# Attention software pipeline deepened by one step with a fourth probability buffer, and the spread constants moved to their own load

A Trainium2 kernel in raw Bass, reviewed for correctness before it was run.

## The reference

~~~python
import jax, jax.numpy as jnp
from jax import lax
import numpy as np
D_MODEL = 1024
BATCH = 1
SEQ = 512
DEPTH = 2
CHUNK = 64
HEAD_DIM = 64
ROPE_THETA = 10000.0
RMS_EPS = 1e-6
A_Q_HEADS = 8
A_KV_HEADS = 2
A_WINDOW = 128
A_WINDOW_CHUNKS = A_WINDOW // CHUNK
B_HEADS = 4
B_LEFT_CHUNKS = 8
REL_CLIP = 128
C_HEADS = 4
C_BLOCK = 128
D_FF = 2816
CONV_WIDTH = 3
A_Q = A_Q_HEADS * HEAD_DIM
A_KV = A_KV_HEADS * HEAD_DIM
B_HD = B_HEADS * HEAD_DIM
C_HD = C_HEADS * HEAD_DIM
IN_SPLITS = [A_Q, A_KV, A_KV, B_HD, B_HD, B_HD, C_HD, C_HD, C_HD, C_HEADS]
N_IN = sum(IN_SPLITS)
N_BRANCH = 3
kernel_name = "hybrid_gated_swa_chunkrel_fox_convglu"
def rmsnorm(x, g):
    xf = x.astype(jnp.float32)
    y = xf * lax.rsqrt(jnp.mean(xf * xf, axis=-1, keepdims=True) + RMS_EPS)
    return (y * g.astype(jnp.float32)).astype(x.dtype)
def rope(t, pos):
    d = t.shape[-1]
    inv = ROPE_THETA ** (-jnp.arange(0, d, 2, dtype=jnp.float32) / d)
    ang = pos[:, None] * inv[None, :]
    cos, sin = jnp.cos(ang)[:, None, :], jnp.sin(ang)[:, None, :]
    tf = t.astype(jnp.float32)
    t1, t2 = tf[..., : d // 2], tf[..., d // 2:]
    return jnp.concatenate([t1 * cos - t2 * sin, t2 * cos + t1 * sin], axis=-1).astype(t.dtype)
def chunk_band(t, n_prev):
    b, s, h, d = t.shape
    nc = s // CHUNK
    tc = t.reshape(b, nc, CHUNK, h, d)
    tp = jnp.pad(tc, ((0, 0), (n_prev, 0), (0, 0), (0, 0), (0, 0)))
    return jnp.concatenate([tp[:, j:j + nc] for j in range(n_prev + 1)], axis=2)
def band_valid(nc, n_prev):
    c = jnp.arange(nc)[:, None]
    kk = jnp.arange((n_prev + 1) * CHUNK)[None, :]
    return (c - n_prev + kk // CHUNK) >= 0
def swa_sink_attention(q, k, v, sinks):
    b, s, hq, d = q.shape
    nc = s // CHUNK
    g = hq // A_KV_HEADS
    n_prev = A_WINDOW_CHUNKS - 1
    qc = q.reshape(b, nc, CHUNK, A_KV_HEADS, g, d)
    kb, vb = chunk_band(k, n_prev), chunk_band(v, n_prev)
    logits = jnp.einsum('bnqhgd,bnkhd->bnhgqk', qc, kb).astype(jnp.float32) * (d ** -0.5)
    valid = band_valid(nc, n_prev)
    logits = jnp.where(valid[None, :, None, None, None, :], logits, -jnp.inf)
    sink = jnp.broadcast_to(sinks.astype(jnp.float32).reshape(1, 1, A_KV_HEADS, g, 1, 1),
                            logits.shape[:-1] + (1,))
    probs = jax.nn.softmax(jnp.concatenate([logits, sink], axis=-1), axis=-1)[..., :-1]
    out = jnp.einsum('bnhgqk,bnkhd->bnqhgd', probs.astype(v.dtype), vb)
    return out.reshape(b, s, hq * d)
def chunk_relpos_attention(q, k, v, rel_table):
    b, s, h, d = q.shape
    nc = s // CHUNK
    n_prev = B_LEFT_CHUNKS
    kw = (n_prev + 1) * CHUNK
    qc = q.reshape(b, nc, CHUNK, h, d)
    kb, vb = chunk_band(k, n_prev), chunk_band(v, n_prev)
    logits = jnp.einsum('bnqhd,bnkhd->bnhqk', qc, kb).astype(jnp.float32) * (d ** -0.5)
    rel = jnp.arange(CHUNK)[:, None] + n_prev * CHUNK - jnp.arange(kw)[None, :]
    idx = jnp.clip(rel, -REL_CLIP, REL_CLIP) + REL_CLIP
    bias = rel_table.astype(jnp.float32)[:, idx]
    logits = logits + bias[None, None]
    valid = band_valid(nc, n_prev)
    logits = jnp.where(valid[None, :, None, None, :], logits, -jnp.inf)
    probs = jax.nn.softmax(logits, axis=-1)
    out = jnp.einsum('bnhqk,bnkhd->bnqhd', probs.astype(v.dtype), vb)
    return out.reshape(b, s, h * d)
def forgetting_attention(q, k, v, log_f):
    b, s, h, d = q.shape
    nb = s // C_BLOCK
    F = jnp.cumsum(log_f, axis=1)
    Fk = F.transpose(0, 2, 1)
    qb = q.reshape(b, nb, C_BLOCK, h, d).transpose(1, 0, 2, 3, 4)
    Fqb = F.reshape(b, nb, C_BLOCK, h).transpose(1, 0, 3, 2)
    starts = jnp.arange(nb) * C_BLOCK
    key_pos = jnp.arange(s)
    def block(args):
        q_blk, Fq, t0 = args
        logits = jnp.einsum('bqhd,bshd->bhqs', q_blk, k).astype(jnp.float32) * (d ** -0.5)
        logits = logits + Fq[..., None] - Fk[:, :, None, :]
        qpos = t0 + jnp.arange(C_BLOCK)
        logits = jnp.where(key_pos[None, :] <= qpos[:, None], logits, -jnp.inf)
        p = jax.nn.softmax(logits, axis=-1)
        return jnp.einsum('bhqs,bshd->bqhd', p.astype(v.dtype), v)
    out = lax.map(block, (qb, Fqb, starts))
    return out.transpose(1, 0, 2, 3, 4).reshape(b, s, h * d)
def hybrid_mixer(xn, w_in, b_f, sinks, rel_table, w_gate, b_gate, w_br_a, w_br_b, w_br_c, w_out):
    b, s, _ = xn.shape
    u = xn @ w_in
    offs = [int(o) for o in np.cumsum(IN_SPLITS)[:-1]]
    qa, ka, va, qb, kb, vb, qc, kc, vc, fc = jnp.split(u, offs, axis=-1)
    pos = jnp.arange(s, dtype=jnp.float32)
    hd = HEAD_DIM
    qa = rope(qa.reshape(b, s, A_Q_HEADS, hd), pos)
    ka = rope(ka.reshape(b, s, A_KV_HEADS, hd), pos)
    ya = swa_sink_attention(qa, ka, va.reshape(b, s, A_KV_HEADS, hd), sinks)
    yb = chunk_relpos_attention(qb.reshape(b, s, B_HEADS, hd), kb.reshape(b, s, B_HEADS, hd),
                                vb.reshape(b, s, B_HEADS, hd), rel_table)
    log_f = jax.nn.log_sigmoid((fc + b_f).astype(jnp.float32))
    yc = forgetting_attention(qc.reshape(b, s, C_HEADS, hd), kc.reshape(b, s, C_HEADS, hd),
                              vc.reshape(b, s, C_HEADS, hd), log_f)
    gates = jax.nn.sigmoid(xn @ w_gate + b_gate).reshape(b, s, N_BRANCH, D_MODEL)
    merged = (gates[:, :, 0] * (ya @ w_br_a) + gates[:, :, 1] * (yb @ w_br_b)
              + gates[:, :, 2] * (yc @ w_br_c))
    return merged @ w_out
def conv_glu_ffn(xn, w_up, conv_w, conv_b, w_down):
    h = xn @ w_up
    s = h.shape[1]
    hp = jnp.pad(h, ((0, 0), (CONV_WIDTH - 1, 0), (0, 0)))
    hc = conv_b
    for j in range(CONV_WIDTH):
        hc = hc + hp[:, j:j + s] * conv_w[j]
    gate, up = jnp.split(hc, 2, axis=-1)
    return (jax.nn.silu(gate) * up) @ w_down
def setup_inputs(seed: int = 0) -> dict:
    key = jax.random.key(seed)
    ks = jax.random.split(key, 20)
    f32 = jnp.float32
    def nrm(k, shape, scale):
        return jax.random.normal(k, shape, f32) * scale
    L = DEPTH
    return {
        "x": nrm(ks[0], (BATCH, SEQ, D_MODEL), 1.0),
        "norm1_g": 1.0 + nrm(ks[1], (L, D_MODEL), 0.02),
        "w_in": nrm(ks[2], (L, D_MODEL, N_IN), D_MODEL ** -0.5),
        "b_f": 3.0 + nrm(ks[3], (L, C_HEADS), 0.5),
        "sinks": nrm(ks[4], (L, A_Q_HEADS), 0.5),
        "rel_bias": nrm(ks[5], (L, B_HEADS, 2 * REL_CLIP + 1), 0.1),
        "w_gate": nrm(ks[6], (L, D_MODEL, N_BRANCH * D_MODEL), D_MODEL ** -0.5),
        "b_gate": nrm(ks[7], (L, N_BRANCH * D_MODEL), 0.02),
        "w_br_a": nrm(ks[8], (L, A_Q, D_MODEL), A_Q ** -0.5),
        "w_br_b": nrm(ks[9], (L, B_HD, D_MODEL), B_HD ** -0.5),
        "w_br_c": nrm(ks[10], (L, C_HD, D_MODEL), C_HD ** -0.5),
        "w_out": nrm(ks[11], (L, D_MODEL, D_MODEL), D_MODEL ** -0.5),
        "norm2_g": 1.0 + nrm(ks[12], (L, D_MODEL), 0.02),
        "w_up": nrm(ks[13], (L, D_MODEL, 2 * D_FF), D_MODEL ** -0.5),
        "conv_w": nrm(ks[14], (L, CONV_WIDTH, 2 * D_FF), CONV_WIDTH ** -0.5),
        "conv_b": nrm(ks[15], (L, 2 * D_FF), 0.02),
        "w_down": nrm(ks[16], (L, D_FF, D_MODEL), D_FF ** -0.5),
        "final_g": 1.0 + nrm(ks[17], (D_MODEL,), 0.02),
    }
def reference(x, norm1_g, w_in, b_f, sinks, rel_bias, w_gate, b_gate, w_br_a, w_br_b, w_br_c,
              w_out, norm2_g, w_up, conv_w, conv_b, w_down, final_g):
    h = x
    for l in range(DEPTH):
        h = h + hybrid_mixer(rmsnorm(h, norm1_g[l]), w_in[l], b_f[l], sinks[l], rel_bias[l],
                             w_gate[l], b_gate[l], w_br_a[l], w_br_b[l], w_br_c[l], w_out[l])
        h = h + conv_glu_ffn(rmsnorm(h, norm2_g[l]), w_up[l], conv_w[l], conv_b[l], w_down[l])
    return rmsnorm(h, final_g)
_drawn_inputs = setup_inputs
def setup_inputs(seed=0):
    import zlib
    import numpy as np
    out = dict(_drawn_inputs(seed))
    spreads = {}
    factors = {'norm1_g': 5.404,
     'sinks': 8.0,
     'rel_bias': 6.722,
     'b_gate': 8.0,
     'norm2_g': 2.786,
     'final_g': 2.873}
    for name, (base, spread) in spreads.items():
        noise = np.random.default_rng([zlib.crc32(name.encode()), seed]).standard_normal(out[name].shape)
        drawn = base * np.exp(spread * noise) if base else spread * noise
        out[name] = __import__('jax').numpy.asarray(drawn.astype(out[name].dtype))
    for name, factor in factors.items():
        out[name] = (out[name] * factor).astype(out[name].dtype)
    return out
~~~

## The kernel before

This version passed the check below.

Parts that the change does not touch are left out, as marked.

~~~python
from contextlib import ExitStack
import concourse.bass as bass
import numpy as np
from concourse import mybir
F32 = mybir.dt.float32
F32R = mybir.dt.float32r
ACT = mybir.ActivationFunctionType
ALU = mybir.AluOpType
P = 128
L = 2
S = 512
D = 1024
C = D // P
T = S // P
HD = 64
Q_SCALE = HD ** -0.5
EPS = 1e-6
A_PAIRS, B_PAIRS, C_PAIRS = 4, 2, 2
PAIRS = A_PAIRS + B_PAIRS + C_PAIRS
REL_CLIP = 128
EXT = P + S
D_FF = 2816
FF = D_FF // P
HALVES = (12, 10)
NEG = -1e30
LOWEST = -3e38
RAW = 4
SPL = 2
SLOT = 8 * P
WIN = [("win", i) for i in range(18)]
GATES = [u for b in range(3) for p in range(C // 2)
         for u in (("gate", b, 2 * p), ("gate", b, 2 * p + 1), ("proj", b, p))]
WOUT = [("wout", m) for m in range(C)]
MIX = WIN + GATES + WOUT
NMIX = len(MIX)
NUP = 2 * FF
NDOWN = 2 * 2 * C
UNITS = NMIX + NUP + NDOWN
PROJ_K = (A_PAIRS, B_PAIRS, C_PAIRS)
PROJ_K0 = (0, A_PAIRS, A_PAIRS + B_PAIRS)
Q_WIN = {0: 0, 1: 1, 2: 2, 3: 3, 6: 4, 7: 5, 12: 6, 13: 7}
K_WIN = {4: 0, 8: 1, 9: 2, 14: 3, 15: 4}
V_WIN = {5: 0, 10: 1, 11: 2, 16: 3, 17: 4}
ROPE = [0, 1, 2, 3, 4]
V_AT = {7: 0, 12: 1, 13: 2, 18: 3, 19: 4}
AUG_AT = 15
REL_AT = 14
F_AT = 2
STEPS = [(p, t, s) for p in range(PAIRS) for t in range(T) for s in range(2)]
NSTEP = len(STEPS)
SPLIT_QK = [[("q", p, s, s) for s in range(2)] +
            [("k", max(0, p - 3), s, to) for s in range(2) for to in (s, 1 - s) if p == 0 or p >= A_PAIRS]
            for p in range(PAIRS)]
QK_AT = [sum(len(x) for x in SPLIT_QK[:p]) for p in range(PAIRS + 1)]
QK_UNIT = 6
FIRST_B = A_PAIRS * T * 2
FIRST_C = (A_PAIRS + B_PAIRS) * T * 2
def steps_per_unit():
    n = [0] * NMIX
    left = NSTEP + 3
    for u in range(NMIX):
        if u < 7:
            want = 0
        elif u < 18:
            want = 3
        elif u < 26:
            want = 2
        else:
            want = 1
        n[u] = min(want, left)
        left -= n[u]
    assert left == 0
    first = [sum(n[:u]) for u in range(NMIX)]
    return n, first
# ... lines 75 to 89 left out
AHEAD, INSIDE, GMIX = groups_of_mixer()
NBANK = 4
assert GMIX % NBANK == 0 and NMIX % SPL == 0 and NUP % RAW == 0 and NDOWN % RAW == 0
def const_array():
    i, j = np.arange(P)[:, None], np.arange(2 * P)[None, :]
    chunk = S // 8
    parts = {}
    parts["ident"] = np.eye(P)
    parts["mean"] = np.full((P, P), 1.0 / D)
    age = (i // chunk + 2) - j // chunk
    parts["mask_a"] = np.where((age == 0) | (age == 1), 0.0, NEG)
    parts["mask_b"] = np.where(j[:, :P] // chunk <= i // chunk, 0.0, NEG)
    parts["mask_c"] = np.concatenate([np.zeros((P, S - P)), np.where(j[:, :P] <= i, 0.0, NEG)], 1)
    spread = np.zeros((P, 2, 2, P))
    spread1 = np.zeros((P, 2))
    for f in range(4):
        for part in range(2):
            spread[f, 0, part, 32 * f + part] = 1.0
            spread[f, 1, part, 32 * f + 2 + part] = -1.0
            spread1[32 * f + 2 + part, 0] = spread1[32 * f + part, 1] = 1.0
    parts["spread"] = spread.reshape(P, 4 * P)
    parts["spread1"] = spread1
    parts["eps"] = np.full((P, 1), EPS)
    return np.concatenate([parts[n] for n in CONST_AT], 1).astype(np.float32)
CONST_AT, CONST_COLS = {}, 0
for _name, _n in (("ident", P), ("mean", P), ("mask_a", 2 * P), ("mask_b", P), ("mask_c", S), ("spread", 4 * P),
                  ("spread1", 2), ("eps", 1)):
    CONST_AT[_name] = (CONST_COLS, _n)
    CONST_COLS += _n
def rotary_table():
    inv = np.float32(10000.0) ** (-np.arange(0, HD, 2, dtype=np.float32) / np.float32(HD))
    ang = np.arange(S, dtype=np.float32)[None, :] * inv.astype(np.float32)[:, None]
    rows = np.tile(ang, (P // (HD // 2), 1)).astype(np.float64)
    return np.stack([np.cos(rows), np.sin(rows)], 1).astype(np.float32)
def qk_items(i):
    p, j = i // (2 * T) + 1, i % (2 * T) - 1
    return SPLIT_QK[p][j:j + 1] if p < PAIRS and j >= 0 else []
def width(step):
    p, t, _ = STEPS[step]
# ... lines 129 to 135 left out
def raw_dmas(n):
    if n < NMIX:
        u = MIX[n]
        return 2 if (u[0] == "win" and 0 < u[1] < 4) or (u[0] == "proj" and u[1] == 0) else 1
    return 1
RAW_PER_LAYER = [sum(raw_dmas(n) for n in range(UNITS) if raw_slot(n) == s) for s in range(RAW)]
RAW_AT_FFN = [sum(raw_dmas(n) for n in range(NMIX) if raw_slot(n) == s) for s in range(RAW)]
# ... lines 143 to 147 left out
def build(nc, A):
    with ExitStack() as ctx:
        def sb(name, shape, dt=F32):
            return ctx.enter_context(nc.sbuf_tensor(name, shape, dt))
        def ps(name):
            return ctx.enter_context(nc.psum_tensor(name, [P, S], F32))
        def sem(name):
            return ctx.enter_context(nc.semaphore(name))
# ... lines 156 to 162 left out
        v = sb("v", [P, 5, T, P])
        raw = sb("raw", [P, RAW, SLOT])
        whi = sb("whi", [P, SPL, SLOT], F32R)
        wlo = sb("wlo", [P, SPL, SLOT], F32R)
        rt = sb("rt", [P, S])
        tab = sb("tab", [P, 2, S])
        f_rows = sb("f_rows", [P, 2, S], F32R)
        spread = sb("spread", [4, 2, 2, P], F32R)
        rel = sb("rel", [P, 4, S])
        prob = [sb(f"prob{i}", [P, S]) for i in range(3)]
        probT = [sb(f"probT{i}", [P, S]) for i in range(2)]
        tmp = [sb(f"tmp{i}", [P, S]) for i in range(2)]
        consts = sb("consts", [P, CONST_COLS])
        def const(name):
            at, n = CONST_AT[name]
            return consts[:, at:at + n]
        ident, mean = const("ident"), const("mean")
        mask_a, mask_b, mask_c = const("mask_a"), const("mask_b"), const("mask_c")
        spread1, eps = const("spread1"), const("eps")
        gains = sb("gains", [P, (2 * L + 1) * C])
        conv = sb("conv", [P, L * 2 * FF * 4])
# ... lines 184 to 189 left out
        mx = sb("mx", [P, 4])
        nmx = sb("nmx", [P, 4])
        sums = sb("sums", [P, 4])
        sink_e = sb("sink_e", [P, 4])
        rsum = sb("rsum", [P, 4])
        hi_f = hg[:, 0].bitcast(F32)
        rel_ext = nc.dram_tensor("rel_ext", [L * 4, P, EXT], F32, kind="Internal").ap()
        x_in = q[:, :, :].rearrange("p c s -> p (c s)").rearrange("p (t d) -> p t d", t=T)
        out_st = x_in
        ext = k[0:8, 0:2, :].rearrange("p c s -> p (c s)")
        relr = k[0:8, 2, 0:2 * REL_CLIP + 1]
        sq = probT
        ssum = prob[2]
        f_lin, f_aux, f_min, f_cum = prob[0], prob[1], prob[2], probT[0]
        rot, vt = tmp
        q_st = [act2[:, p] for p in range(PAIRS)]
        f_part = [act2[0:4, PAIRS - 1, i, :] for i in range(2)]
        acc = [q[:, m, :] for m in range(6)] + [k[:, 0, :], v[:, 0].rearrange("p t d -> p (t d)")]
        MERGED_AT = [0, 1, 2, 3, 4, 5, 8, 9]
        def k_st(kc, s):
            return act2[:, PAIRS + 2 * (kc % 2) + s]
        HP = S + 2
# ... lines 212 to 215 left out
        bank = [ps(f"dense{i}") for i in range(NBANK)]
        bank_s = [ps("scores0"), ps("scores1")]
        bank_t = ps("turned")
        bank_y = ps("branch")
        raw_in = [sem(f"raw_in{i}") for i in range(RAW)]
        ident_in = sem("ident_in")
        gains_in = sem("gains_in")
        const_in = sem("const_in")
        x_in_s = [sem(f"x_in{i}") for i in range(4)]
        rel_in = sem("rel_in")
# ... lines 226 to 267 left out
        half_b = signal("half_b", 1)
        rel_m = signal("rel_m", 4)
        scores = signal("scores", NSTEP, 1)
        s_max = signal("s_max", NSTEP, 2)
        s_neg = signal("s_neg", NSTEP, 1)
        s_exp = signal("s_exp", NSTEP)
        s_tot = signal("s_tot", FIRST_B)
        s_rcp = signal("s_rcp", NSTEP)
        s_norm = signal("s_norm", NSTEP)
        turned = signal("turned", NSTEP, 3)
        p_t = signal("p_t", NSTEP, 1)
        pv = signal("pv", NSTEP, 2)
        y_hi = signal("y_hi", PAIRS)
        y_lo = signal("y_lo", PAIRS, 1)
        gate_x = signal("gate_x", 3 * C)
        gate_t = signal("gate_t", 3 * C, 1)
        prod = signal("prod", 2 * C)
        summed = signal("summed", 3 * C)
        m_hi = signal("m_hi", C)
# ... lines 287 to 296 left out
        glu_lo = signal("glu_lo", FF, 2)
        spread_r = sem("spread_r")
        y_fin = sem("y_fin")
        t_fin = sem("t_fin")
# ... lines 301 to 344 left out
        def _(sp):
# ... lines 346 to 413 left out
            def load_layer_head(l):
                wait_alone(sp, "sp", scores.sem, scores.at(l, -1))
                sp.dma_start(tab[:, :, :], A["rotary"]).then_inc(tab_in, 16)
                wait_alone(sp, "sp", wf_lo_s.sem, wf_lo_s.at(l, -1))
                sp.dma_start(wf[:, :, :], one(w_in[dsl(l, 1), :, :, 18 * P:18 * P + 4])).then_inc(wf_in, 16)
# ... lines 419 to 449 left out
            sp.wait_ge(stored, 2 * T * 16)
        @block.tensor
        def _(pe):
            mm = nc.tensor.matmul
            pe.sem_inc(used.sem, used.head)
            pe.sem_inc(turned.sem, turned.head)
            pe.sem_inc(pv.sem, pv.head)
            pe.sem_inc(scores.sem, scores.head)
            pe.sem_inc(v_turn.sem, v_turn.head)
            pe.wait_ge(ident_in, 16)
            for c in range(C):
                if c % 2 == 0:
                    pe.wait_ge(x_in_s[c // 2], 16)
                if c >= 4:
                    pe.wait_ge(h_new.sem, c - 3)
                for t in range(T):
                    last = nc.tensor.transpose(bank[c % 4][:, t * P:(t + 1) * P], x_in[:, t, c * P:(c + 1) * P],
                                               ident[:, :])
                last.then_inc(x_turned, 1)
            pe.wait_ge(const_in, 32)
            def split_mm(out, col, s, xhi, xlo, start, stop, m=P):
                a, b = whi[:, s, col:col + m], wlo[:, s, col:col + m]
                mm(out, a, xhi, start=start, stop=False)
                mm(out, a, xlo, start=False, stop=False)
                return mm(out, b, xhi, start=False, stop=stop)
            def bank_free(l, g):
                if g < NBANK:
                    pe.wait_ge(h_new.sem, h_new.at(l, g - NBANK))
                else:
                    sig, e = freed[g - NBANK]
                    pe.wait_ge(sig.sem, sig.at(l, e))
            def mean_squares(l, e):
                pe.wait_ge(ssum_done.sem, ssum_done.at(l, e * C - 1))
                mm(bank_t[:, :], mean, ssum[:, :], start=True, stop=True).then_inc(ms.sem, 1)
            def step_scores(l, i):
                p, t, s = STEPS[i]
# ... lines 486 to 489 left out
                forget = p >= A_PAIRS + B_PAIRS
                if s == 0 and t == 0:
                    pe.wait_ge(qk_lo.sem, qk_lo.at(l, QK_AT[p + 1] - 1))
                    if forget:
                        pe.wait_ge(aug.sem, aug.at(l, 1))
                b = bank_s[i % 2]
                n = max(w, 2 * P)
                a, kk = q_st[p][:, s, t * P:(t + 1) * P], k_st(kc, s)
# ... lines 498 to 501 left out
                    last = mm(b[:, 0:n], f_rows[f:f + 4, 0, t * P:(t + 1) * P], f_rows[f:f + 4, 1, 0:n],
                              start=False, stop=True)
                last.then_inc(scores.sem, 1)
            def step_turn(l, i):
                pe.wait_ge(s_norm.sem, s_norm.at(l, i))
                pe.wait_ge(p_t.sem, p_t.at(l, i - 1))
                if i == 0:
                    pe.wait_ge(v_done.sem, v_done.at(l, 0))
                for j in range(width(i) // P):
                    last = nc.tensor.transpose(bank_t[:, j * P:(j + 1) * P], prob[i % 3][:, j * P:(j + 1) * P],
                                               ident[:, :])
                last.then_inc(turned.sem, 1)
            def step_pv(l, i):
                p, t, s = STEPS[i]
                pe.wait_ge(p_t.sem, p_t.at(l, i))
                if (t, s) == (0, 0):
                    pe.wait_ge(y_lo.sem, y_lo.at(l, p - 1))
                vc = 0 if p < A_PAIRS else p - 3
                if (t, s) == (0, 0):
                    pe.wait_ge(v_done.sem, v_done.at(l, vc))
                nk = width(i) // P
                for j in range(nk):
                    last = mm(bank_y[s * HD:(s + 1) * HD, t * P:(t + 1) * P],
                              v[:, vc, t + 1 - nk + j, s * HD:(s + 1) * HD],
                              probT[i % 2][:, j * P:(j + 1) * P], start=j == 0, stop=j == nk - 1)
                last.then_inc(pv.sem, 1)
            def attention_step(l, i):
                if i < NSTEP:
                    step_scores(l, i)
                if 2 <= i < NSTEP + 2:
                    step_turn(l, i - 2)
                if 3 <= i:
                    step_pv(l, i - 3)
            def turn_v(l, c, out):
                pe.wait_ge(qkv.sem, qkv.at(l, [i for i in V_WIN if V_WIN[i] == c][0]))
                for t in range(T):
                    last = nc.tensor.transpose(out[:, t * P:(t + 1) * P], vt[:, t * P:(t + 1) * P], ident[:, :])
                return last
            def ahead(l, n):
                if n == F_AT:
                    pe.wait_ge(wf_lo_s.sem, wf_lo_s.at(l, 0))
                    pe.wait_ge(rms.sem, rms.at(l, 0))
                    for c in range(C):
                        mm(bank_t[0:4, :], wf_hi[:, c, :], hg[:, 0, c, :], start=c == 0, stop=False)
                        mm(bank_t[0:4, :], wf_hi[:, c, :], hg[:, 1, c, :], start=False, stop=False)
                        last = mm(bank_t[0:4, :], wf_lo[:, c, :], hg[:, 0, c, :], start=False, stop=c == C - 1)
                    last.then_inc(f_ps.sem, 1)
                if V_AT.get(n) == 0:
                    pe.wait_ge(f_x.sem, f_x.at(l, 0))
                    turn_v(l, 0, bank_t).then_inc(v_turn.sem, 1)
                for kind, c, g in AHEAD[n]:
                    bank_free(l, g)
# ... lines 554 to 556 left out
                    else:
                        pe.wait_ge(spread_r, 1)
                        pe.wait_ge(f_lo.sem, f_lo.at(l, 0))
                        mm(bank[g % 4][:, :], spread[:, c, 0, :], f_part[0], start=True, stop=False)
                        mm(bank[g % 4][:, :], spread[:, c, 1, :], f_part[1], start=False, stop=True).then_inc(group.sem, 1)
            def mixer_tiles(u):
                if u[0] in ("win", "gate"):
# ... lines 564 to 646 left out
            for i in range(2 * T):
# ... lines 648 to 652 left out
                for c in range(4):
                    last = nc.tensor.transpose(bank[i % 4][:, c * P:(c + 1) * P],
                                               h[:, 4 * half + c, t * P:(t + 1) * P], ident[:, :])
                last.then_inc(t_fin, 1)
        @block.scalar
        def _(act):
            fn = nc.scalar.activation
            act.sem_inc(p_t.sem, p_t.head)
            act.sem_inc(gate_t.sem, gate_t.head)
            def split_hi(l, n, s, r, arrived, cols):
                act.wait_ge(raw_in[r], arrived)
                act.wait_ge(used.sem, used.at(l, n - SPL))
                fn(whi[:, s, 0:cols], raw[:, r, 0:cols], ACT.Copy).then_inc(w_hi.sem, 1)
            def split_hi_mixer(l, n):
                split_hi(l, n, n % SPL, raw_slot(n), raw_value(l, n), unit_cols(MIX[n]))
            def split_hi_ffn(l, f, r, cols):
                split_hi(l, NMIX + f, r % SPL, r, raw_value_ffn(l, f, r), cols)
            def gained_hi(m, row, ready):
                act.wait_ge(h_new.sem, ready)
                fn(hg[:, 0, m, :], h[:, m, :], ACT.Copy, scale=gain(row, m)).then_inc(hg_hi.sem, 1)
            def square(m, ready, free_sq):
                act.wait_ge(h_new.sem, ready)
                if free_sq is not None:
                    act.wait_ge(ssum_done.sem, free_sq)
                fn(sq[m % 2][:, :], h[:, m, :], ACT.Square).then_inc(sq_done.sem, 1)
            def norm_chunk(l, e, m):
                row, ready = 2 * l + 1 + e, h_new.at(l, e * C + m)
                free_sq = ssum_done.at(l, e * C + m - 2) if m >= 2 else None
                if m < C - 1:
                    gained_hi(m, row, ready)
                square(m, ready, free_sq)
                if m == C - 1:
                    gained_hi(m, row, ready)
            def root(l, e):
                act.wait_ge(ms.sem, ms.at(l, e))
                fn(rt[:, :], bank_t[:, :], ACT.Sqrt, bias=eps).then_inc(rms.sem, 1)
            act.dma_start(ident, A["consts"][:, 0:P]).then_inc(ident_in, 16)
            act.dma_start(gains[:, :], A["gains"]).then_inc(gains_in, 16)
            act.dma_start(relr, A["rel_rev"]).then_inc(rel_in, 16)
            act.dma_start(consts[:, P:], A["consts"][:, P:]).then_inc(const_in, 16)
            act.dma_start(conv[:, :], A["conv"]).then_inc(const_in, 16)
            act.wait_ge(gains_in, 16)
            for c in range(C):
                gained_hi(c, 0, c + 1)
                square(c, c + 1, c - 1 if c >= 2 else None)
                if c == 1:
                    split_hi(0, 0, 0, 0, 16, SLOT)
            act.wait_ge(const_in, 32)
            fn(spread[:, :, :, :].rearrange("p c i n -> p (c i n)"), const("spread")[0:4, :], ACT.Copy).then_inc(spread_r, 1)
            def forget_abs(l):
                act.wait_ge(small_in, 16 * l + 16)
                act.wait_ge(f_x.sem, f_x.at(l, 0))
                fn(f_aux[0:4, :], f_lin[0:4, :], ACT.Abs, bias=small[0:4, 3 * C + 8:3 * C + 9]).then_inc(f_abs.sem, 1)
            def forget_exp(l):
                act.wait_ge(f_abs.sem, f_abs.at(l, 0))
                fn(f_aux[0:4, :], f_aux[0:4, :], ACT.Exp, scale=-1.0).then_inc(f_exp.sem, 1)
            def forget_log(l):
                act.wait_ge(f_exp.sem, f_exp.at(l, 0))
                fn(f_aux[0:4, :], f_aux[0:4, :], ACT.Ln, bias=1.0).then_inc(f_log.sem, 1)
            def forget_hi(l):
                act.wait_ge(f_sum.sem, f_sum.at(l, 0))
                fn(f_part[0], f_cum[0:4, :], ACT.Copy).then_inc(f_hi.sem, 1)
            def split_qk_hi(l, item):
                kind, c, s, to = item
# ... lines 717 to 719 left out
                if kind == "q":
                    fn(q_st[c][r, s, :], q[r, c, :], ACT.Copy).then_inc(qk_hi.sem, 1)
                else:
                    fn(k_st(c, s)[to * HD:(to + 1) * HD, 0, :], k[r, c, :], ACT.Copy).then_inc(qk_hi.sem, 1)
            def step_exp(l, i):
                p, _, s = STEPS[i]
                w, r = width(i), i % 4
                act.wait_ge(s_neg.sem, s_neg.at(l, i))
                if p < A_PAIRS:
                    head = p + A_PAIRS * s
                    fn(sink_e[:, r:r + 1], small[:, 3 * C + head:3 * C + head + 1], ACT.Exp, bias=nmx[:, r:r + 1])
                fn(prob[i % 3][:, 0:w], prob[i % 3][:, 0:w], ACT.Exp, bias=nmx[:, r:r + 1],
                   accum_out=sums[:, r:r + 1]).then_inc(s_exp.sem, 1)
            def step_copy(l, i):
                w = width(i)
                act.wait_ge(turned.sem, turned.at(l, i))
                act.wait_ge(pv.sem, pv.at(l, i - 2))
                fn(probT[i % 2][:, 0:w], bank_t[:, 0:w], ACT.Copy).then_inc(p_t.sem, 1)
            def branch_hi(l, p):
                act.wait_ge(pv.sem, pv.at(l, 8 * p + 7))
                fn(act2[:, p, 0, :], bank_y[:, :], ACT.Copy).then_inc(y_hi.sem, 1)
            def attention_step(l, i):
                if 2 <= i < NSTEP + 2:
                    step_copy(l, i - 2)
                if 3 <= i and (i - 3) % 8 == 7:
                    branch_hi(l, (i - 3) // 8)
                if i < NSTEP:
                    step_exp(l, i)
                for item in qk_items(i):
                    split_qk_hi(l, item)
            def rotate(l, n):
                g = INSIDE[n][0]
                act.wait_ge(used.sem, used.at(l, n))
                if n > 0:
                    act.wait_ge(qkv.sem, qkv.at(l, n - 1))
                scale = Q_SCALE if n in Q_WIN else 1.0
                for r in range(4):
                    src, sign = (r + 1, -scale) if r % 2 == 0 else (r - 1, scale)
                    last = fn(rot[32 * r:32 * r + 32, :], bank[g % 4][32 * src:32 * src + 32, :], ACT.Copy, scale=sign)
                last.then_inc(rotated.sem, 1)
            def merged_hi(l, m):
                act.wait_ge(summed.sem, summed.at(l, 2 * C + m))
                fn(act2[:, MERGED_AT[m], 0, :], acc[m], ACT.Copy, scale=0.5).then_inc(m_hi.sem, 1)
            def after(l, n):
                u = MIX[n]
                if u[0] == "win" and u[1] in ROPE:
                    rotate(l, n)
                if u[0] == "gate":
# ... lines 768 to 771 left out
                    t = tmp[u[2] % 2]
                    fn(t[:, :], t[:, :], ACT.Tanh, scale=0.5, bias=gate_b[:, e:e + 1]).then_inc(gate_t.sem, 1)
                if u[0] == "proj" and u[1] == 2:
                    for m in (2 * u[2], 2 * u[2] + 1):
                        merged_hi(l, m)
# ... lines 777 to 779 left out
            def conv_tap2(l, i, jj, pair):
                act.wait_ge(hp.sem, hp.at(l, 2 * pair + i))
                act.wait_ge(glu_lo.sem, glu_lo.at(l, pair - 2))
                fn(cv[i][jj], hpad[i][jj][:, 2:HP], ACT.Identity, scale=cpar(l, i * FF + pair, 2),
                   bias=cpar(l, i * FF + pair, 3)).then_inc(tap2.sem, 1)
            def up_pair(l, half, j, jj, before):
                f, pair = UP0[half] + 2 * j, PAIR0[half] + j
# ... lines 787 to 795 left out
            def gated(l, half, j, jj):
                pair = PAIR0[half] + j
                conv_tap2(l, 1, jj, pair)
                act.wait_ge(tap0.sem, tap0.at(l, 2 * pair))
                fn(th[jj], cv[0][jj], ACT.Tanh, scale=0.5).then_inc(tanh.sem, 1)
                act.wait_ge(glu.sem, glu.at(l, pair))
                fn(act2[:, dsl(j, 1), 0, :].rearrange("p c s -> p (c s)"), th[jj], ACT.Copy).then_inc(glu_hi.sem, 1)
            with act.Fori(0, L) as l:
                for n in range(NMIX):
# ... lines 805 to 808 left out
                    if n == 0:
                        act.wait_ge(wf_in, 16 * l + 16)
                        fn(wf_hi[:, :, :], wf[:, :, :], ACT.Copy).then_inc(wf_hi_s.sem, 1)
                        root(l, 0)
                    if n > 0:
# ... lines 814 to 851 left out
            act.wait_ge(ms.sem, ms.at(L, 0))
            fn(stat[:, 0, :], bank_t[:, 0:T], ACT.Sqrt, bias=eps).then_inc(rms.sem, 1)
            act.wait_ge(rrms_fin, 1)
            for i in range(1, 2 * T, 2):
                act.wait_ge(t_fin, i + 1)
                fn(out_st[:, i // 2, S:2 * S], bank[i % 4][:, :], ACT.Copy, scale=stat[:, 1, i // 2:i // 2 + 1]).then_inc(o_fin_a, 1)
        @block.vector
        def _(dve):
# ... lines 860 to 907 left out
            def forget_x(l):
                dve.wait_ge(f_ps.sem, f_ps.at(l, 0))
                ve.tensor_tensor(f_lin[0:4, :], bank_t[0:4, :], rt[0:4, :], ALU.mult).then_inc(f_x.sem, 1)
            def forget_sum(l):
                dve.wait_ge(f_abs.sem, f_abs.at(l, 0))
# ... lines 913 to 919 left out
            def mask_rel(l):
                dve.wait_ge(relrow_in, 64 * l + 64)
                for i in range(4):
                    ve.tensor_tensor(rel[:, i, S - P:S], rel[:, i, S - P:S], mask_b, ALU.add).then_inc(rel_m.sem, 1)
            def forget_lo(l):
                dve.wait_ge(f_hi.sem, f_hi.at(l, 0))
# ... lines 926 to 937 left out
            def step_max(l, i):
                p, t, s = STEPS[i]
                w, r = width(i), i % 4
                if i == FIRST_B:
                    dve.wait_ge(rel_m.sem, rel_m.at(l, 3))
                if p < A_PAIRS:
                    bias = mask_a[:, 2 * P - w:2 * P]
                elif p < A_PAIRS + B_PAIRS:
                    bias = rel[:, 2 * (p - A_PAIRS) + s, S - w:S]
                else:
                    bias = mask_c[:, S - w:S]
                dve.wait_ge(scores.sem, scores.at(l, i))
                wait_alone(dve, "dve", turned.sem, turned.at(l, i - 3))
                ve.tensor_tensor_reduce(out=prob[i % 3][:, 0:w], in0=bank_s[i % 2][:, 0:w], in1=bias, scale=1.0,
                                        scalar=LOWEST, op0=ALU.add, op1=ALU.max,
                                        accum_out=mx[:, r:r + 1]).then_inc(s_max.sem, 1)
                dve.wait_ge(s_max.sem, s_max.at(l, i))
                if p < A_PAIRS:
                    head = p + A_PAIRS * s
                    if i == 0:
                        dve.wait_ge(small_in, 16 * l + 16)
                    ve.tensor_scalar(nmx[:, r:r + 1], mx[:, r:r + 1], small[:, 3 * C + head:3 * C + head + 1], -1.0,
                                     ALU.max, ALU.mult).then_inc(s_neg.sem, 1)
                else:
                    ve.tensor_scalar(nmx[:, r:r + 1], mx[:, r:r + 1], -1.0, None, ALU.mult).then_inc(s_neg.sem, 1)
            def step_norm(l, i):
                p, _, _ = STEPS[i]
                w, r = width(i), i % 4
                dve.wait_ge(s_exp.sem, s_exp.at(l, i))
                if p < A_PAIRS:
                    ve.tensor_tensor(sums[:, r:r + 1], sums[:, r:r + 1], sink_e[:, r:r + 1], ALU.add).then_inc(s_tot.sem, 1)
                    dve.wait_ge(s_tot.sem, s_tot.at(l, i))
                ve.reciprocal(rsum[:, r:r + 1], sums[:, r:r + 1]).then_inc(s_rcp.sem, 1)
                dve.wait_ge(s_rcp.sem, s_rcp.at(l, i))
                ve.tensor_scalar(prob[i % 3][:, 0:w], prob[i % 3][:, 0:w], rsum[:, r:r + 1], None,
                                 ALU.mult).then_inc(s_norm.sem, 1)
            def branch_lo(l, p):
                dve.wait_ge(y_hi.sem, y_hi.at(l, p))
                ve.tensor_tensor(act2[:, p, 1, :], bank_y[:, :], act2[:, p, 0, :].bitcast(F32),
                                 ALU.subtract).then_inc(y_lo.sem, 1)
            def attention_step(l, i):
                if i < NSTEP:
                    step_max(l, i)
                if 1 <= i < NSTEP + 1:
                    step_norm(l, i - 1)
                if 3 <= i and (i - 3) % 8 == 7:
                    branch_lo(l, (i - 3) // 8)
                for item in qk_items(i - 1):
                    p = (i - 1) // (2 * T) + 1
                    split_qk_lo(l, QK_AT[p] + SPLIT_QK[p].index(item), item)
            def ahead(l, n):
                if n == F_AT:
                    forget_x(l)
                if V_AT.get(n) == 0:
                    dve.wait_ge(v_turn.sem, v_turn.at(l, 0))
                    ve.tensor_copy(v[:, 0].rearrange("p t d -> p (t d)"), bank_t[:, :]).then_inc(v_done.sem, 1)
                for kind, c, g in AHEAD[n]:
                    if kind == "v":
                        dve.wait_ge(v_turn.sem, v_turn.at(l, c))
                        ve.tensor_copy(v[:, c].rearrange("p t d -> p (t d)"), bank[g % 4][:, :]).then_inc(v_done.sem, 1)
                    else:
                        dve.wait_ge(group.sem, group.at(l, c))
                        ve.tensor_scalar(f_rows[:, c, :], bank[g % 4][:, :], spread1[:, c:c + 1], None,
                                         ALU.add).then_inc(aug.sem, 1)
            def after(l, n):
                u, g = MIX[n], INSIDE[n][0]
                b = bank[g % 4]
                if u[0] == "wout" and u[1] > 0:
                    norm_lo(l, u[1] - 1, u[1] - 1, 2 * l + 1)
                if u[0] != "proj":
                    dve.wait_ge(used.sem, used.at(l, n))
                if u[0] == "win":
                    i = u[1]
                    if i in ROPE:
                        scale = Q_SCALE if i in Q_WIN else 1.0
                        dst = q[:, Q_WIN[i], :] if i in Q_WIN else k[:, K_WIN[i], :]
                        dve.wait_ge(rotated.sem, rotated.at(l, i))
                        ve.scalar_tensor_tensor(out=dst, in0=b[:, :], scalar=scale, in1=tab[:, 0, :],
                                                op0=ALU.mult, op1=ALU.mult).then_inc(rope_cos.sem, 1)
                        ve.tensor_tensor(rot[:, :], rot[:, :], tab[:, 1, :], ALU.mult).then_inc(rope_sin.sem, 1)
# ... lines 1018 to 1087 left out
            def down_evac(l, half, u, m):
                if half == 1 and m > 0:
                    norm_lo(l, C + m - 1, m - 1, 2 * l + 2)
                dve.wait_ge(used.sem, used.at(l, NMIX + DOWN0[half] + u))
                ve.tensor_tensor(h[:, m, :], h[:, m, :], bank[m % NBANK][:, :],
                                 ALU.add).then_inc(h_new.sem if half else h_mid.sem, 1)
            def up_pair(l, half, j, jj, before, before2):
                f = UP0[half] + 2 * j
                if not (half == 0 and isinstance(j, int) and j == 0):
                    split_lo_ffn(l, f, 2 * jj, SLOT)
                if before2:
                    gated_lo(l, half, j - 2, jj)
                elif before and half == 0:
                    reciprocal_rms(l, 1)
                    ve.memset(pads[:, :, 0:2], 0.0).then_inc(pad0.sem, 1)
# ... lines 1103 to 1109 left out
                    down_evac(l, 0, 2 * C - 1, C - 1)
                split_lo_ffn(l, f + 1, 2 * jj + 1, SLOT)
                if before:
                    gated(l, half, j - 1, 1 - jj)
                if before or half == 1:
                    hp_evac(l, half, 0, j, jj)
            def halve_gate_bias(l):
                dve.wait_ge(small_in, 16 * l + 16)
                ve.tensor_scalar(gate_b[:, :], small[:, 0:3 * C], 0.5, None, ALU.mult).then_inc(half_b.sem, 1)
            dve.wait_ge(const_in, 32)
            with dve.Fori(0, L) as l:
                for n in range(NMIX):
                    if n + 1 < NMIX:
                        split_lo_mixer(l, n + 1)
                    else:
                        split_lo_ffn(l, 0, 0, SLOT)
                    if n == 0:
                        dve.wait_ge(wf_hi_s.sem, wf_hi_s.at(l, 0))
                        ve.tensor_tensor(wf_lo[:, :, :], wf[:, :, :], wf_hi[:, :, :].bitcast(F32),
# ... lines 1129 to 1178 left out
            for c in range(C):
                dve.wait_ge(sq_done.sem, sq_done.at(L, c - C))
                ve.tensor_scalar(h[:, c, :], h[:, c, :], gain(2 * L, c), None, ALU.mult).then_inc(y_fin, 1)
            dve.wait_ge(rms.sem, rms.at(L, 0))
            ve.reciprocal(stat[:, 1, :], stat[:, 0, :]).then_inc(rrms_fin, 1)
# ... lines 1184 to 1207 left out
def kernel(**inputs):
    import concourse.bacc as bacc
    from concourse.bass_utils import run_bass_kernel_spmd
    a = {name: np.ascontiguousarray(x) for name, x in inputs.items()}
    def chunks(x):
        x = x.reshape(*x.shape[:-1], -1, P)
        return np.moveaxis(x, -1, 0)
    norms = np.stack([a["norm1_g"], a["norm2_g"]], 1).reshape(2 * L, D)
    small = np.zeros((L, P, 3 * C + 9), np.float32)
    small[:, :, 0:3 * C] = np.moveaxis(chunks(a["b_gate"]), 0, 1)
    small[:, :, 3 * C:3 * C + 8] = a["sinks"][:, None, :]
    small[:, 0:4, 3 * C + 8] = a["b_f"]
    conv = np.concatenate([a["conv_w"], a["conv_b"][:, None, :]], 1)
    conv = np.moveaxis(chunks(conv), 2, 3).reshape(P, -1)
    first = np.concatenate([a["w_in"][:, :, h * HD:(h + 1) * HD] for h in (0, A_PAIRS)], 2)
    arrays = {
        "x": a["x"], "w_in": a["w_in"], "w_first": np.concatenate([first, first[:1]], 0), "w_gate": a["w_gate"], "w_br_a": a["w_br_a"], "w_br_b": a["w_br_b"],
        "w_br_c": a["w_br_c"], "w_out": a["w_out"], "w_up": a["w_up"], "w_down": a["w_down"],
        "gains": chunks(np.concatenate([norms, a["final_g"][None]], 0)).reshape(P, -1),
        "conv": conv, "small": small,
        "rel_rev": a["rel_bias"][:, :, ::-1].reshape(L * 4, 2 * REL_CLIP + 1),
        "consts": const_array(), "rotary": rotary_table(),
    }
    nc = bacc.Bacc("TRN2", target_bir_lowering=False, num_devices=1)
    aps = {}
    for name, x in arrays.items():
        arrays[name] = np.ascontiguousarray(x)
        aps[name] = nc.dram_tensor(f"in_{name}", x.shape, F32, kind="ExternalInput").ap()
    aps["out"] = nc.dram_tensor("out_0", (1, S, D), F32, kind="ExternalOutput").ap()
    build(nc, aps)
    r = run_bass_kernel_spmd(nc, [{f"in_{n}": x for n, x in arrays.items()}], core_ids=[0])
    return r.results[0]["out_0"]
~~~

## The change

The change gives each attention step one more step of slack between its softmax and the transpose of its probabilities. The transpose now trails the scores by `TURN = 3` steps and the value product by `PV = 4`, so the tensor engine should wait less on the exponent and the normalisation. A fourth `prob` buffer holds the extra step in flight. Its 2 KiB per partition come from taking the 512 `spread` columns out of `consts` and loading them as a 4-row array into space in `v` that is idle at the start.

~~~diff
--- before.py
+++ after.py
@@ -47,8 +47,10 @@
 REL_AT = 14
 F_AT = 2
 STEPS = [(p, t, s) for p in range(PAIRS) for t in range(T) for s in range(2)]
 NSTEP = len(STEPS)
+TURN, PV = 3, 4
+NPROB = TURN + 1
 SPLIT_QK = [[("q", p, s, s) for s in range(2)] +
             [("k", max(0, p - 3), s, to) for s in range(2) for to in (s, 1 - s) if p == 0 or p >= A_PAIRS]
             for p in range(PAIRS)]
 QK_AT = [sum(len(x) for x in SPLIT_QK[:p]) for p in range(PAIRS + 1)]
@@ -56,9 +58,9 @@
 FIRST_B = A_PAIRS * T * 2
 FIRST_C = (A_PAIRS + B_PAIRS) * T * 2
 def steps_per_unit():
     n = [0] * NMIX
-    left = NSTEP + 3
+    left = NSTEP + PV
     for u in range(NMIX):
         if u < 7:
             want = 0
         elif u < 18:
@@ -99,24 +101,27 @@
     age = (i // chunk + 2) - j // chunk
     parts["mask_a"] = np.where((age == 0) | (age == 1), 0.0, NEG)
     parts["mask_b"] = np.where(j[:, :P] // chunk <= i // chunk, 0.0, NEG)
     parts["mask_c"] = np.concatenate([np.zeros((P, S - P)), np.where(j[:, :P] <= i, 0.0, NEG)], 1)
-    spread = np.zeros((P, 2, 2, P))
     spread1 = np.zeros((P, 2))
+    for f in range(4):
+        for part in range(2):
+            spread1[32 * f + 2 + part, 0] = spread1[32 * f + part, 1] = 1.0
+    parts["spread1"] = spread1
+    parts["eps"] = np.full((P, 1), EPS)
+    return np.concatenate([parts[n] for n in CONST_AT], 1).astype(np.float32)
+CONST_AT, CONST_COLS = {}, 0
+for _name, _n in (("ident", P), ("mean", P), ("mask_a", 2 * P), ("mask_b", P), ("mask_c", S),
+                  ("spread1", 2), ("eps", 1)):
+    CONST_AT[_name] = (CONST_COLS, _n)
+    CONST_COLS += _n
+def spread_array():
+    spread = np.zeros((4, 2, 2, P), np.float32)
     for f in range(4):
         for part in range(2):
             spread[f, 0, part, 32 * f + part] = 1.0
             spread[f, 1, part, 32 * f + 2 + part] = -1.0
-            spread1[32 * f + 2 + part, 0] = spread1[32 * f + part, 1] = 1.0
-    parts["spread"] = spread.reshape(P, 4 * P)
-    parts["spread1"] = spread1
-    parts["eps"] = np.full((P, 1), EPS)
-    return np.concatenate([parts[n] for n in CONST_AT], 1).astype(np.float32)
-CONST_AT, CONST_COLS = {}, 0
-for _name, _n in (("ident", P), ("mean", P), ("mask_a", 2 * P), ("mask_b", P), ("mask_c", S), ("spread", 4 * P),
-                  ("spread1", 2), ("eps", 1)):
-    CONST_AT[_name] = (CONST_COLS, _n)
-    CONST_COLS += _n
+    return spread.reshape(4, 4 * P)
 def rotary_table():
     inv = np.float32(10000.0) ** (-np.arange(0, HD, 2, dtype=np.float32) / np.float32(HD))
     ang = np.arange(S, dtype=np.float32)[None, :] * inv.astype(np.float32)[:, None]
     rows = np.tile(ang, (P // (HD // 2), 1)).astype(np.float64)
@@ -168,9 +173,9 @@
         tab = sb("tab", [P, 2, S])
         f_rows = sb("f_rows", [P, 2, S], F32R)
         spread = sb("spread", [4, 2, 2, P], F32R)
         rel = sb("rel", [P, 4, S])
-        prob = [sb(f"prob{i}", [P, S]) for i in range(3)]
+        prob = [sb(f"prob{i}", [P, S]) for i in range(NPROB)]
         probT = [sb(f"probT{i}", [P, S]) for i in range(2)]
         tmp = [sb(f"tmp{i}", [P, S]) for i in range(2)]
         consts = sb("consts", [P, CONST_COLS])
         def const(name):
@@ -197,8 +202,9 @@
         x_in = q[:, :, :].rearrange("p c s -> p (c s)").rearrange("p (t d) -> p t d", t=T)
         out_st = x_in
         ext = k[0:8, 0:2, :].rearrange("p c s -> p (c s)")
         relr = k[0:8, 2, 0:2 * REL_CLIP + 1]
+        spread_in = v[0:4, 0].rearrange("p t d -> p (t d)")
         sq = probT
         ssum = prob[2]
         f_lin, f_aux, f_min, f_cum = prob[0], prob[1], prob[2], probT[0]
         rot, vt = tmp
@@ -273,9 +279,9 @@
         s_exp = signal("s_exp", NSTEP)
         s_tot = signal("s_tot", FIRST_B)
         s_rcp = signal("s_rcp", NSTEP)
         s_norm = signal("s_norm", NSTEP)
-        turned = signal("turned", NSTEP, 3)
+        turned = signal("turned", NSTEP, NPROB)
         p_t = signal("p_t", NSTEP, 1)
         pv = signal("pv", NSTEP, 2)
         y_hi = signal("y_hi", PAIRS)
         y_lo = signal("y_lo", PAIRS, 1)
@@ -465,9 +471,9 @@
                 for t in range(T):
                     last = nc.tensor.transpose(bank[c % 4][:, t * P:(t + 1) * P], x_in[:, t, c * P:(c + 1) * P],
                                                ident[:, :])
                 last.then_inc(x_turned, 1)
-            pe.wait_ge(const_in, 32)
+            pe.wait_ge(const_in, 48)
             def split_mm(out, col, s, xhi, xlo, start, stop, m=P):
                 a, b = whi[:, s, col:col + m], wlo[:, s, col:col + m]
                 mm(out, a, xhi, start=start, stop=False)
                 mm(out, a, xlo, start=False, stop=False)
@@ -507,9 +513,9 @@
                 pe.wait_ge(p_t.sem, p_t.at(l, i - 1))
                 if i == 0:
                     pe.wait_ge(v_done.sem, v_done.at(l, 0))
                 for j in range(width(i) // P):
-                    last = nc.tensor.transpose(bank_t[:, j * P:(j + 1) * P], prob[i % 3][:, j * P:(j + 1) * P],
+                    last = nc.tensor.transpose(bank_t[:, j * P:(j + 1) * P], prob[i % NPROB][:, j * P:(j + 1) * P],
                                                ident[:, :])
                 last.then_inc(turned.sem, 1)
             def step_pv(l, i):
                 p, t, s = STEPS[i]
@@ -527,12 +533,12 @@
                 last.then_inc(pv.sem, 1)
             def attention_step(l, i):
                 if i < NSTEP:
                     step_scores(l, i)
-                if 2 <= i < NSTEP + 2:
-                    step_turn(l, i - 2)
-                if 3 <= i:
-                    step_pv(l, i - 3)
+                if TURN <= i < NSTEP + TURN:
+                    step_turn(l, i - TURN)
+                if PV <= i:
+                    step_pv(l, i - PV)
             def turn_v(l, c, out):
                 pe.wait_ge(qkv.sem, qkv.at(l, [i for i in V_WIN if V_WIN[i] == c][0]))
                 for t in range(T):
                     last = nc.tensor.transpose(out[:, t * P:(t + 1) * P], vt[:, t * P:(t + 1) * P], ident[:, :])
@@ -690,16 +696,17 @@
             act.dma_start(gains[:, :], A["gains"]).then_inc(gains_in, 16)
             act.dma_start(relr, A["rel_rev"]).then_inc(rel_in, 16)
             act.dma_start(consts[:, P:], A["consts"][:, P:]).then_inc(const_in, 16)
             act.dma_start(conv[:, :], A["conv"]).then_inc(const_in, 16)
+            act.dma_start(spread_in, A["spread"]).then_inc(const_in, 16)
             act.wait_ge(gains_in, 16)
             for c in range(C):
                 gained_hi(c, 0, c + 1)
                 square(c, c + 1, c - 1 if c >= 2 else None)
                 if c == 1:
                     split_hi(0, 0, 0, 0, 16, SLOT)
-            act.wait_ge(const_in, 32)
-            fn(spread[:, :, :, :].rearrange("p c i n -> p (c i n)"), const("spread")[0:4, :], ACT.Copy).then_inc(spread_r, 1)
+            act.wait_ge(const_in, 48)
+            fn(spread[:, :, :, :].rearrange("p c i n -> p (c i n)"), spread_in, ACT.Copy).then_inc(spread_r, 1)
             def forget_abs(l):
                 act.wait_ge(small_in, 16 * l + 16)
                 act.wait_ge(f_x.sem, f_x.at(l, 0))
                 fn(f_aux[0:4, :], f_lin[0:4, :], ACT.Abs, bias=small[0:4, 3 * C + 8:3 * C + 9]).then_inc(f_abs.sem, 1)
@@ -727,9 +734,9 @@
                 act.wait_ge(s_neg.sem, s_neg.at(l, i))
                 if p < A_PAIRS:
                     head = p + A_PAIRS * s
                     fn(sink_e[:, r:r + 1], small[:, 3 * C + head:3 * C + head + 1], ACT.Exp, bias=nmx[:, r:r + 1])
-                fn(prob[i % 3][:, 0:w], prob[i % 3][:, 0:w], ACT.Exp, bias=nmx[:, r:r + 1],
+                fn(prob[i % NPROB][:, 0:w], prob[i % NPROB][:, 0:w], ACT.Exp, bias=nmx[:, r:r + 1],
                    accum_out=sums[:, r:r + 1]).then_inc(s_exp.sem, 1)
             def step_copy(l, i):
                 w = width(i)
                 act.wait_ge(turned.sem, turned.at(l, i))
@@ -738,12 +745,12 @@
             def branch_hi(l, p):
                 act.wait_ge(pv.sem, pv.at(l, 8 * p + 7))
                 fn(act2[:, p, 0, :], bank_y[:, :], ACT.Copy).then_inc(y_hi.sem, 1)
             def attention_step(l, i):
-                if 2 <= i < NSTEP + 2:
-                    step_copy(l, i - 2)
-                if 3 <= i and (i - 3) % 8 == 7:
-                    branch_hi(l, (i - 3) // 8)
+                if TURN <= i < NSTEP + TURN:
+                    step_copy(l, i - TURN)
+                if PV <= i and (i - PV) % 8 == 7:
+                    branch_hi(l, (i - PV) // 8)
                 if i < NSTEP:
                     step_exp(l, i)
                 for item in qk_items(i):
                     split_qk_hi(l, item)
@@ -946,10 +953,10 @@
                     bias = rel[:, 2 * (p - A_PAIRS) + s, S - w:S]
                 else:
                     bias = mask_c[:, S - w:S]
                 dve.wait_ge(scores.sem, scores.at(l, i))
-                wait_alone(dve, "dve", turned.sem, turned.at(l, i - 3))
-                ve.tensor_tensor_reduce(out=prob[i % 3][:, 0:w], in0=bank_s[i % 2][:, 0:w], in1=bias, scale=1.0,
+                wait_alone(dve, "dve", turned.sem, turned.at(l, i - NPROB))
+                ve.tensor_tensor_reduce(out=prob[i % NPROB][:, 0:w], in0=bank_s[i % 2][:, 0:w], in1=bias, scale=1.0,
                                         scalar=LOWEST, op0=ALU.add, op1=ALU.max,
                                         accum_out=mx[:, r:r + 1]).then_inc(s_max.sem, 1)
                 dve.wait_ge(s_max.sem, s_max.at(l, i))
                 if p < A_PAIRS:
@@ -968,9 +975,9 @@
                     ve.tensor_tensor(sums[:, r:r + 1], sums[:, r:r + 1], sink_e[:, r:r + 1], ALU.add).then_inc(s_tot.sem, 1)
                     dve.wait_ge(s_tot.sem, s_tot.at(l, i))
                 ve.reciprocal(rsum[:, r:r + 1], sums[:, r:r + 1]).then_inc(s_rcp.sem, 1)
                 dve.wait_ge(s_rcp.sem, s_rcp.at(l, i))
-                ve.tensor_scalar(prob[i % 3][:, 0:w], prob[i % 3][:, 0:w], rsum[:, r:r + 1], None,
+                ve.tensor_scalar(prob[i % NPROB][:, 0:w], prob[i % NPROB][:, 0:w], rsum[:, r:r + 1], None,
                                  ALU.mult).then_inc(s_norm.sem, 1)
             def branch_lo(l, p):
                 dve.wait_ge(y_hi.sem, y_hi.at(l, p))
                 ve.tensor_tensor(act2[:, p, 1, :], bank_y[:, :], act2[:, p, 0, :].bitcast(F32),
@@ -979,10 +986,10 @@
                 if i < NSTEP:
                     step_max(l, i)
                 if 1 <= i < NSTEP + 1:
                     step_norm(l, i - 1)
-                if 3 <= i and (i - 3) % 8 == 7:
-                    branch_lo(l, (i - 3) // 8)
+                if PV <= i and (i - PV) % 8 == 7:
+                    branch_lo(l, (i - PV) // 8)
                 for item in qk_items(i - 1):
                     p = (i - 1) // (2 * T) + 1
                     split_qk_lo(l, QK_AT[p] + SPLIT_QK[p].index(item), item)
             def ahead(l, n):
@@ -1115,9 +1122,9 @@
                     hp_evac(l, half, 0, j, jj)
             def halve_gate_bias(l):
                 dve.wait_ge(small_in, 16 * l + 16)
                 ve.tensor_scalar(gate_b[:, :], small[:, 0:3 * C], 0.5, None, ALU.mult).then_inc(half_b.sem, 1)
-            dve.wait_ge(const_in, 32)
+            dve.wait_ge(const_in, 48)
             with dve.Fori(0, L) as l:
                 for n in range(NMIX):
                     if n + 1 < NMIX:
                         split_lo_mixer(l, n + 1)
@@ -1225,9 +1232,9 @@
         "w_br_c": a["w_br_c"], "w_out": a["w_out"], "w_up": a["w_up"], "w_down": a["w_down"],
         "gains": chunks(np.concatenate([norms, a["final_g"][None]], 0)).reshape(P, -1),
         "conv": conv, "small": small,
         "rel_rev": a["rel_bias"][:, :, ::-1].reshape(L * 4, 2 * REL_CLIP + 1),
-        "consts": const_array(), "rotary": rotary_table(),
+        "consts": const_array(), "rotary": rotary_table(), "spread": spread_array(),
     }
     nc = bacc.Bacc("TRN2", target_bir_lowering=False, num_devices=1)
     aps = {}
     for name, x in arrays.items():
~~~

## The check

The check is the build for the chip, then a run in the instruction-level simulator with its race detector on. The run must end, and the outputs must be finite and agree with the reference within bounds. The ways it can end:

A. it passes
B. a data race: two accesses to the same memory (SBUF, PSUM or DRAM) that nothing orders, a PSUM bank conflict among them
C. a semaphore race: a wait that different increments can meet, or an increment or clear that is not ordered with a wait and can change what the wait sees
D. deadlock or hang: instructions wait on each other for ever, whether the build finds the cycle, the simulator stops, or the run times out
E. NaN or inf turns up in an output or on the way
F. wrong values: finite, but they differ from the reference by more than the check allows
G. a read of memory that was never written or still holds another tile's data, or an access out of bounds
H. the build refuses the kernel: no space, an operand or instruction that the hardware rules do not allow, or a check of the builder such as low-precision accumulation
I. the chip stops the program with an error

## The review, before the run

**SBUF space.** `CONST_COLS` falls from 1667 to 1155, which frees 2048 bytes per partition. The new `prob` tile is 512 fp32, also 2048 bytes. The balance is unchanged.

**Spread load.** `spread_in` is `v[0:4, 0]` viewed as [4, 512]. The values match the old rows 0 to 3. Three DMAs now add to `const_in`, and all three visible waits ask for 48, the full count. ACT reads `spread_in` before its loop. DVE first overwrites `v[:, 0]` after `v_turn`, which follows `qkv` of unit 5. By then DVE has waited on ACT's later `rotated` signals, so the read is ordered first. PE still waits on `spread_r`.

**`prob` ring.** `step_max(i)` overwrites `prob[i % 4]` after waiting on `turned.at(l, i - NPROB)`. PE runs `step_turn(i-4)` in step i-1, before `scores(i)`, so this wait closes no cycle. `turned.head` rises to 4 to match the distance.

**Statistics ring.** `mx`, `nmx`, `sums`, `sink_e` and `rsum` use `i % 4`. `step_norm(i)` still runs in DVE step i+1 and has waited on `s_exp(i)`, long before `step_max(i+4)`. Safe.

**`bank_t` and `probT`.** `step_turn(i)` waits on `p_t(i-1)`, and `step_copy(i)` waits on `turned(i)` and `pv(i-2)`. The lag between transpose and product is still one step, so two `probT` buffers suffice.

**`bank_y`.** `branch_hi` and `branch_lo` move with `PV`. The next pair's first product waits on `y_lo(p-1)`, issued one step earlier. Safe within the step stream.

**Aliases.** `f_lin`, `f_aux`, `f_min` and `ssum` sit in `prob[0..2]`, whose first writes remain at steps 0, 1 and 2. `prob[3]` has no visible alias. `acc[7]` is `v[:, 0]`; its first write follows the A projection, hence `y_lo(3)` and all A products.

**Placement of steps in units.** This deserves the least trust. `steps_per_unit` gives 3 steps to units 7 to 17 (33), 2 to units 18 to 25 (16), then 1 each.
- Before, 67 steps left 18 singles, units 26 to 43.
- Now, 68 steps leave 19 singles, units 26 to 44.

`WIN` has 18 units and each branch has 12, so branch C begins at 42. `MIX[42]` and `MIX[43]` are gates, and `MIX[44]` is `("proj", 2, 0)`. That projection reads `act2` of pairs 6 and 7, so it must wait for `y_lo(7)`.

`branch_lo(7)` runs at step 63 + `PV`. It was step 66 in unit 43, one unit before its consumer. It is now step 67 in unit 44, the consumer itself. The boundary `u < 26` fitted the old count exactly: 34 steps over units 18 to 43 need eight doubles. It was not moved to 27.

If PE waits for `y_lo(7)` on entering unit 44, or issues a projection tile before its attention step, it never reaches `step_pv(l, 63)`. ACT then waits in `branch_hi` on `pv.at(l, 63)`, DVE waits on `y_hi`, and PE waits on `y_lo`. `assert left == 0` does not detect this.

The kernel passes only if PE issues the attention step of unit 44 before that unit's wait for `y_lo(7)`. The PE unit body is left out. Spreading steps among the dense tiles is the natural arrangement, and the exact old fit suggests unit 44 was a hard limit.

The other branches keep room. `y_lo(3)` comes at step 35 in unit 19, before unit 20. `y_lo(5)` comes at step 51 in unit 28, before unit 32.

**Numerics.** The arithmetic is unchanged.

Chances: A 36%, B 3%, C 2%, D 54%, E 1%, F 1%, G 1%, H 2%, I 0%.

Forecast: D.

## The result

The version deadlocked.

~~~text
DeadlockException: Deadlock detected!
simulate(): machine quiescent with 19 timeline(s) still parked — deadlock:
  core 0 I-10446: parked on SemWait { wait: SyncWait { sync_type: semaphore, id: 127, ant_name: Some("sq_done"), wait_mode: sem_ge_reg, wait_value: None, wait_reg: Some("Pool_tmp_10443") }, receive_overhead_ns: 8 }
  core 0 I-3531: parked on DeviceAcquire { device: Engine { engine: PE, component: WAIT_STAGE }, role: OTHER, parts: DeviceParts { mask: 65535, mode: 0 } }
  core 0 I-3531: parked on SemWait { wait: SyncWait { sync_type: semaphore, id: 167, ant_name: Some("y_lo"), wait_mode: sem_ge_reg, wait_value: None, wait_reg: Some("PE_tmp_3528") }, receive_overhead_ns: 29 }
  core 0 I-3532: parked on DeviceAcquire { device: Engine { engine: PE, component: WAIT_STAGE }, role: OTHER, parts: DeviceParts { mask: 65535, mode: 0 } }
  core 0 I-3533: parked on DeviceAcquire { device: Engine { engine: PE, component: WAIT_STAGE }, role: OTHER, parts: DeviceParts { mask: 65535, mode: 0 } }
  core 0 I-3534: parked on DeviceAcquire { device: Engine { engine: PE, component: WAIT_STAGE }, role: OTHER, parts: DeviceParts { mask: 65535, mode: 0 } }
  core 0 I-3535: parked on DeviceAcquire { device: Engine { engine: PE, component: WAIT_STAGE }, role: OTHER, parts: DeviceParts { mask: 65535, mode: 0 } }
  core 0 I-3536: parked on DeviceAcquire { device: Engine { engine: PE, component: WAIT_STAGE }, role: OTHER, parts: DeviceParts { mask: 65535, mode: 0 } }
  core 0 I-3538: parked on DeviceAcquire { device: Engine { engine: PE, component: WAIT_STAGE }, role: OTHER, parts: DeviceParts { mask: 65535, mode: 0 } }
  core 0 I-603: parked on SemWait { wait: SyncWait { sync_type: semaphore, id: 120, ant_name: Some("w_lo"), wait_mode: sem_ge_reg, wait_value: None, wait_reg: Some("SP_tmp_600") }, receive_overhead_ns: 0 }
  core 0 I-6432: parked on SemWait { wait: SyncWait { sync_type: semaphore, id: 165, ant_name: Some("pv"), wait_mode: sem_ge_reg, wait_value: None, wait_reg: Some("Activation_tmp_6391") }, receive_overhead_ns: 8 }
  core 0 I-6434: parked on DeviceAcquire { device: Engine { engine: Activation, component: WAIT_STAGE }, role: OTHER, parts: DeviceParts { mask: 65535, mode: 0 } }
  core 0 I-9213: parked on SemWait { wait: SyncWait { sync_type: semaphore, id: 166, ant_name: Some("y_hi"), wait_mode: sem_ge_reg, wait_value: None, wait_reg: Some("DVE_tmp_9210") }, receive_overhead_ns: 7 }
  core 0 I-9215: parked on DeviceAcquire { device: Engine { engine: DVE, component: WAIT_STAGE }, role: OTHER, parts: DeviceParts { mask: 65535, mode: 0 } }
[cut]
~~~

## The repair

A later version passed the same check. Against the failing version:

~~~diff
--- before.py
+++ after.py
@@ -59,19 +59,19 @@
 FIRST_C = (A_PAIRS + B_PAIRS) * T * 2
 def steps_per_unit():
     n = [0] * NMIX
     left = NSTEP + PV
     for u in range(NMIX):
         if u < 7:
             want = 0
         elif u < 18:
             want = 3
-        elif u < 26:
+        elif u < 28:
             want = 2
         else:
             want = 1
         n[u] = min(want, left)
         left -= n[u]
     assert left == 0
     first = [sum(n[:u]) for u in range(NMIX)]
     return n, first
 N_STEPS, STEP0 = steps_per_unit()
~~~

## Why

The fault is one count that did not move with the pipeline. `PV = 4` raises `left = NSTEP + PV` from 67 to 68, but the distribution in `steps_per_unit` kept `elif u < 26`.

Units 7 to 17 take 3 steps each, 33 in all (steps 0 to 32). Units 18 to 25 take 2 each, 16 in all (steps 33 to 48). Before, 18 single steps followed in units 26 to 43. Now 19 follow, so step 67 falls in unit 44.

`WIN` has 18 units and each branch of `GATES` has 12, so branch 2 starts at unit 42. `MIX[42]` and `MIX[43]` are gates, and `MIX[44]` is `("proj", 2, 0)`. By `PROJ_K0` and `PROJ_K` this projection consumes pairs 6 and 7, so it needs the last branch output.

Step 67 is the step that completes pair 7:
- PE runs `step_pv(l, 63)`, whose last matmul raises `pv`.
- ACT runs `branch_hi(l, 7)`, which waits on `pv.at(l, 8 * p + 7)` and raises `y_hi`.
- DVE runs `branch_lo(l, 7)`, which waits on `y_hi` and raises `y_lo`.

The tool message shows PE's I-3531 parked on `y_lo`, ACT's I-6432 on `pv` and DVE's I-9213 on `y_hi`. That is a closed ring if PE's `y_lo` wait in unit 44 stands before `step_pv(l, 63)` in PE's stream. The PE body that fixes this order is left out, but the message fits such an order.

The other printed `y_lo` wait, in `step_pv`, does not fit. There, pair p's first product runs at step 8p + 4. The `pv` needed for `y_lo(p - 1)` is raised at step 8p + 3, earlier in the same PE stream, so ACT would not still be parked on it.

The other printed semaphore waits fit the ring. `sq_done` is raised by ACT in `square`, and ACT is stopped. SP's wait on `w_lo` also fits stopped engines, though the lines that raise it are left out.

The repair is one line, `elif u < 28`. Units 18 to 27 now take 20 steps, which leaves 15 singles in units 28 to 42. Step 67 lands in unit 42, two units before its consumer. PE therefore issues `step_pv(l, 63)` before it reaches the projection's wait, and ACT and DVE can answer. No wait is removed or weakened, so this cures the fault.

The earlier branches keep their room. `y_lo(3)` still comes at step 35 in unit 19, before unit 20. `y_lo(5)` comes at step 51, now in unit 27, before unit 32.

The fourth `prob` buffer, the `spread` load and the waits at 48 are unchanged by the repair, and the repaired version passed, so they are not involved.

By the same count a bound of 27 would end in unit 43, as the passing original did (not run). The evidence does not show the register values of the waits or the loop trip. The placement is the same for every `l`, so the first trip already contains the ring.

## On a chip

It should hang on a chip as well, because each of the three engines would be waiting for an increment that lies behind another's wait in program order (not run). The Trainium skill, "Debugging Trainium Hangs", lists an unsatisfiable set of semaphore waits as a cause of kernel hangs, and the TensorE page says that only weight loads are pulled ahead while matmuls stay in program order.

## The review in hindsight

The review was right, in both the letter and the cause. The deciding step was to turn `steps_per_unit` into unit numbers and look up what sits there: "It was step 66 in unit 43, one unit before its consumer. It is now step 67 in unit 44, the consumer itself." It then named the ring of `pv`, `y_hi` and `y_lo`, and those are the three semaphores on which ACT, DVE and PE were parked.

It left open whether PE waits on `y_lo` before the unit's attention step, since those lines are left out, and it kept 36% for a pass on that ground. It also saw that `assert left == 0` cannot detect the fault, because that line checks only that all steps are placed, not where the last one falls. No real flaw shows in the parts that the run can judge.

## What to carry to other kernels

When a software pipeline is made one stage deeper, its drain gets longer too. Recount in which unit the last step falls and compare that with the first unit that consumes its result. An assertion that every step has been placed says nothing about whether each is placed before its consumer. Where the consumer's wait and the producing step share a unit of one in-order engine, check their order within that unit: a wait placed before the step that leads to its increment deadlocks.
